# A change to a kernel

A Trainium2 kernel in raw Bass. Each change is traced through the code before it is run; then its result is given, and at the end why.

## The inputs

From the reference program:

~~~python
D_MODEL = 1024
BATCH = 1
SEQ = 512
DEPTH = 2
CHUNK = 64
N_MIXERS = 2
HEAD_SIZE = 64
N_HEADS = D_MODEL // HEAD_SIZE
D_FF = 4 * D_MODEL
CONV_WIDTH = 3
D_DECAY_LORA = 64
D_AAA_LORA = 64
D_MV_LORA = 32
D_GATE_LORA = 160
N_CONV_LAYERS = (DEPTH + 1) // 2
N_RWKV_LAYERS = DEPTH // 2
N_VRES = max(N_RWKV_LAYERS - 1, 0)
N_MOD = 6
NORM_EPS = 1e-6
GN_EPS = 64e-5
DEPTH_2 = 1
N_MEM = 256
RET_HEADS = 4
RET_DV = D_MODEL // 2 // RET_HEADS
RET_DK = RET_DV // 2
RET_QK_W = RET_HEADS * RET_DK
RET_V_W = RET_HEADS * RET_DV
DIFF_HEADS = 4
DIFF_DH = D_MODEL // 2 // DIFF_HEADS // 2
DIFF_DV = 2 * DIFF_DH
DIFF_QK_W = DIFF_HEADS * 2 * DIFF_DH
DIFF_V_W = DIFF_HEADS * DIFF_DV
MIX_W = RET_V_W + DIFF_V_W
IN_COLS = 2 * RET_QK_W + 2 * RET_V_W + 2 * DIFF_QK_W + DIFF_V_W
XATTN_HEADS = 4
XATTN_DH = D_MODEL // XATTN_HEADS
D_FF_2 = ((8 * D_MODEL // 3 + 127) // 128) * 128
RET_CHUNK = 128
Q_BLOCK = 128
ROPE_BASE = 10000.0
EPS = 1e-6
_drawn_inputs = setup_inputs
def setup_inputs(seed=0):
    out = dict(first_inputs(seed))
    for name, value in second_inputs(seed + 1).items():
        if name != "x":
            out[name + "_2"] = value
    return out
def setup_inputs(seed=0):
    import zlib
    import numpy as np
    out = dict(_drawn_inputs(seed))
    spreads = {}
    factors = {'rw_w1': 8.0,
     'rw_w2': 8.0,
     'rw_a0': 6.881,
     'rw_a1': 6.792,
     'rw_a2': 6.791,
     'rw_k_k': 2.892,
     'rw_ln_w': 6.559,
     'rw_ln_b': 8.0,
     'ffn1_norm_2': 6.202,
     'mix_norm_2': 3.218,
     'ret_out_norm_2': 8.0,
     'diff_lq1_2': 4.721,
     'diff_lk1_2': 8.0,
     'diff_out_norm_2': 25.355,
     'xattn_norm_2': 8.0,
     'mem_norm_2': 8.0,
     'ffn2_norm_2': 21.338,
     'final_norm_2': 8.016}
    for name, (base, spread) in spreads.items():
        noise = np.random.default_rng([zlib.crc32(name.encode()), seed]).standard_normal(out[name].shape)
        drawn = base * np.exp(spread * noise) if base else spread * noise
        out[name] = __import__('jax').numpy.asarray(drawn.astype(out[name].dtype))
    for name, factor in factors.items():
        out[name] = (out[name] * factor).astype(out[name].dtype)
    return out
~~~

## The kernel

This version passes the check below. Parts that the changes do not touch are left out, as marked.

~~~python
from contextlib import ExitStack
import math
from concourse import mybir
F32 = mybir.dt.float32
F32R = mybir.dt.float32r
U32 = mybir.dt.uint32
ALU = mybir.AluOpType
ACT = mybir.ActivationFunctionType
AX = mybir.AxisListType.X
MUL, ADD, SUB, MAXO = ALU.mult, ALU.add, ALU.subtract, ALU.max
VECS = ["g00", "g01", "g10", "g11", "final_g", "cw0", "cw1", "cw2",
        "mu0", "mu1", "mu2", "mu3", "mu4", "mu5", "w0", "a0", "k_k", "k_a", "r_k", "ln_w", "ln_b",
        "ffn1_norm", "mix_norm", "xattn_norm", "mem_norm", "ffn2_norm", "final_norm",
        "ret_norm", "diff_norm"]
VOFF = {n: 8 * i for i, n in enumerate(VECS)}
NRAW = 4
NSPLIT = 3
NADA = 6
AHEAD = 2
PROJ = [("cw_in", "k", 24, 8), ("cw_out", "m", 8, 8),
        ("mw1_0a", "k", 16, 8), ("mw2_0a", "m", 8, 16), ("mw1_0b", "k", 16, 8), ("mw2_0b", "m", 8, 16),
        ("wv", "k", 8, 8), ("dw1", "m", 1, 8), ("aw1", "m", 1, 8), ("aw2", "k", 8, 1),
# ... lines 23 to 28 left out
WIDE = {"k": 8, "h": 4}
def pieces():
    out = []
    for name, kind, nb, kc in PROJ:
        if kind != "m":
            w = min(WIDE[kind], nb)
            out += [(name, g, k, w) for g in range(nb // w) for k in range(kc)]
        else:
            out += [(name, b, k, min(8, kc - k)) for b in range(nb) for k in range(0, kc, 8)]
    return out
class Engines:
    def __init__(self, sems):
        self.sems = sems
        self.q = {n: [] for n in ("pe", "v", "a", "g", "sp")}
        self.count = {n: 0 for n in sems}
        self.seen = {n: {} for n in self.q}
    def emit(self, eng, fn, waits, sem=None, by=1):
        for s, v in flat(waits):
            if self.seen[eng].get(s, 0) < v:
                self.seen[eng][s] = v
                self.q[eng].append((None, self.sems[s], v))
        if sem is None:
            self.q[eng].append((fn, None, 0))
            return None
        self.count[sem] += by
        self.q[eng].append((fn, self.sems[sem], by))
        return (sem, self.count[sem])
    def play(self, name, eng):
        for fn, sem, v in self.q[name]:
            if fn is None:
                eng.wait_ge(sem, v)
            elif sem is None:
                fn(eng)
            else:
                fn(eng).then_inc(sem, v)
def flat(ts):
    out = []
    for t in ts:
        if t is None:
            continue
        if isinstance(t, tuple) and len(t) == 2 and isinstance(t[0], str):
            out.append(t)
        else:
            out += flat(t)
    return out
def build(nc, D, out):
    ctx = ExitStack()
    with ctx:
        def sb(name, shape, dt=F32):
            return ctx.enter_context(nc.sbuf_tensor(name, shape, dt))
        names = ["pe", "v", "a", "g", "out", "cst", "cx", "cb", "cd", "ck"] + [f"r{i}" for i in range(NRAW)] + \
                [f"d{i}" for i in range(NADA)] + [f"e{i}" for i in range(16)]
        sems = {n: ctx.enter_context(nc.semaphore("s_" + n)) for n in names}
        E = Engines(sems)
        ps = ctx.enter_context(nc.psum_tensor("ps", [128, 8, 512], F32))
        X = sb("X", [128, 8, 512])
        GH = sb("GH", [128, 2, 512])
# ... lines 86 to 88 left out
        ones = sb("ones", [128, 128])
# ... lines 90 to 98 left out
        stat = sb("stat", [128, 32])
        eps6 = sb("eps6", [128, 2])
        SQ = (nc.sbuf_base + 31) // 32 * 32
        RG = SQ + 8192
        WK = RG + 40960
        def at_(name, off, shape, dt=F32):
            return nc.alloc_sbuf_tensor_at(name, shape, dt, offset=off)
        sqa = at_("sqa", SQ, [128, 4, 512])
        sqt = [sqa[:, 0], sqa[:, 1]]
        acc, rstd = sqa[:, 2], sqa[:, 3]
# ... lines 109 to 111 left out
        HH = at_("HH", WK, [128, 8, 512], F32R)
        HL = at_("HL", WK + 16384, [128, 8, 512], F32R)
        HID = at_("HID", WK + 32768, [128, 2, 22, 512], F32R)
        tmp_ = at_("tmp", WK + 122880, [128, 4, 512])
# ... lines 116 to 118 left out
        HM = at_("HM", WK + 32768, [128, 2, 16, 512], F32R)
        cvt = at_("cvt", WK + 49152, [128, 2 * 528 + 2 * 512])
        HP = at_("HP", WK, [128, 8 * 513])
        MX = [[at_("M%d%s" % (i, n), WK + 16416 + 32768 * i + 16384 * j, [128, 8, 512], F32R) for j, n in enumerate("HL")]
              for i in range(2)]
        LR = at_("LR", WK + 16416, [128, 2, 8, 512])
        VY = at_("VY", WK + 49184, [128, 2, 8, 512])
        KVA = at_("KVA", WK + 81952, [128, 3, 8, 512])
        T64w = at_("T64w", WK + 131104, [128, 2, 512], F32R)
        T2 = at_("T2", WK + 131104, [128, 2, 512])
        T64a = at_("T64a", WK + 81952, [128, 2, 512], F32R)
        GHs = at_("GHs", WK + 49184, [128, 2, 2, 512], F32R)
# ... lines 131 to 136 left out
        MEM = at_("MEM", WK + 49152, [128, 8, 256])
        MNs = at_("MNs", WK + 57344, [128, 2, 8, 256], F32R)
        KTm = at_("KTm", WK + 73728, [128, 8, 256])
        VFm = at_("VFm", WK + 81920, [128, 8, 256])
        MV = at_("MV", WK + 90112, [128, 2, 1024])
        PTx = at_("PTx", WK + 98304, [128, 2, 2, 512])
        EBx = at_("EBx", WK + 106496, [128, 4, 256])
        tmp2 = at_("tmp2", WK + 112640, [128, 4, 512])
        OUT = at_("OUT", WK + 32768, [128, 8, 512])
        H = HP[:, :].rearrange("p (f t) -> p f t", t=513)
        H8 = HP[:, 0:4096].rearrange("p (f t) -> p f t", t=512)
        L, R = LR[:, 0], LR[:, 1]
        K, V, A = KVA[:, 0], KVA[:, 1], KVA[:, 2]
        def act(o, i, func, *w, scale=1.0, bias=0.0, accum=None):
            if accum is not None:
                return E.emit("a", lambda e: e.activation(o, i, func, bias=bias, scale=scale, accum_out=accum), w, "a")
            return E.emit("a", lambda e: e.activation(o, i, func, bias=bias, scale=scale), w, "a")
        def gtt(o, a, b, op, *w):
            return E.emit("g", lambda e: e.tensor_tensor(o, a, b, op), w, "g")
        def warm(func):
            return act(st[:, 7:8], eps6[:, 0:1], func, t_e0, ("a", E.count["a"]))
        def vcopy(o, i, *w):
            return E.emit("v", lambda e: e.tensor_copy(o, i), w, "v")
        def vtt(o, a, b, op, *w):
            return E.emit("v", lambda e: e.tensor_tensor(o, a, b, op), w, "v")
        def vts(o, a, s1, s2, op0, op1, *w):
            if op1 is None:
                return E.emit("v", lambda e: e.tensor_scalar(o, a, s1, None, op0), w, "v")
            return E.emit("v", lambda e: e.tensor_scalar(o, a, s1, s2, op0, op1), w, "v")
        def vstt(o, a, s, b, op0, op1, *w):
            return E.emit("v", lambda e: e.scalar_tensor_tensor(out=o, in0=a, scalar=s, in1=b, op0=op0, op1=op1), w, "v")
        def vrec(o, i, *w):
            return E.emit("v", lambda e: e.reciprocal(o, i), w, "v")
        def vset(o, val, *w):
            return E.emit("v", lambda e: e.memset(o, val), w, "v")
        def vpred(o, m, d, *w):
            return E.emit("v", lambda e: e.copy_predicated(o, m, d), w, "v")
        def vdot(junk, a, b, o, *w):
            return E.emit("v", lambda e: e.tensor_tensor_reduce(junk, a, b, 1.0, 0.0, MUL, ADD, o), w, "v")
        def vscan(o, d0, d1, *w):
            return E.emit("v", lambda e: e.tensor_tensor_scan(o, d0, d1, 0.0, MUL, ADD), w, "v")
        def vmax(o, i, *w):
            return E.emit("v", lambda e: e.tensor_reduce(o, i, AX, MAXO), w, "v")
        def mm(o, lhsT, rhs, start, stop, *w, inc=False):
            return E.emit("pe", lambda e: e.matmul(o, lhsT, rhs, start=start, stop=stop), w, "pe" if inc else None)
        def tr(o, i, *w, inc=False):
            return E.emit("pe", lambda e: e.transpose(o, i, ident[:, :]), w, "pe" if inc else None)
        def dma(eng, o, i, sem, *w):
            return E.emit(eng, lambda e: e.dma_start(o, i), w, sem, 16)
        bank_free = [[] for _ in range(8)]
# ... lines 187 to 189 left out
        def bank():
            while at["bank"] in busy:
                at["bank"] = (at["bank"] + 1) % 8
            b = at["bank"]
            at["bank"] = (b + 1) % 8
            return b
# ... lines 196 to 198 left out
        nx = {"dma": 0, "split": 0, "use": 0, "stop": [w[0] for w in want].index("gw2")}
        def ahead():
            while nx["split"] < min(nx["use"] + AHEAD + 1, nx["stop"]):
                u = nx["split"]
                s, r = u % NSPLIT, u % NRAW
                n = want[u][3] * 128
                while nx["dma"] <= u:
                    dma_piece()
                th = act(WHs[:, s, 0:n], raw_[:, r, 0:n], ACT.Copy, raw_t[u], spl_free[s])
                tl = vtt(WLs[:, s, 0:n], raw_[:, r, 0:n], WHs[:, s, 0:n].bitcast(F32), SUB, th)
                spl_t[u] = [th, tl]
                raw_free[r] = [tl]
                nx["split"] += 1
            while nx["dma"] < min(nx["split"] + NRAW, nx["stop"]):
                dma_piece()
        def dma_piece():
            u = nx["dma"]
            name, a_, k, n = want[u]
            src = D[name][a_, k] if kinds[name] != "m" else D[name][a_, :, 128 * k:128 * (k + n)]
            raw_t[u] = dma("sp", raw_[:, u % NRAW, 0:128 * n], src, f"r{u % NRAW}", raw_free[u % NRAW])
            nx["dma"] += 1
        kinds = {n: k for n, k, _, _ in PROJ}
        sizes = {n: (nb, kc) for n, _, nb, kc in PROJ}
        def piece(*key):
            u = nx["use"]
            assert want[u][0:3] == key, (want[u], key)
            ahead()
            nx["use"] += 1
            return u % NSPLIT, spl_t[u]
# ... lines 228 to 241 left out
        t_cst = [t_ab, dma("g", msk[:, :], D["msk"], "cd")]
# ... lines 243 to 245 left out
        t_e1 = vset(eps6[:, 1:2], 64e-5)
        def vc(name, f, w=1):
            return vec[:, VOFF[name] + f:VOFF[name] + f + w]
        t = act(sqt[0], cbc[:, 0:512], ACT.Sigmoid, t_c)
        t2 = act(sqt[1], cbc[:, 512:1024], ACT.Sigmoid, t_c)
        t_s = [vtt(cbc[:, 0:512], cbc[:, 0:512], sqt[0], MUL, t), vtt(cbc[:, 512:1024], cbc[:, 512:1024], sqt[1], MUL, t2)]
        sq_free = [t_s[0], t_s[1]]
        mod_t = {}
        def ada_step(n=1):
            for _ in range(n):
                u = at["ada"]
                if u >= 96:
                    return
                at["ada"] = u + 1
                s = u % NADA
                t = dma("g", ada[:, s], D["adaw"][u], f"d{s}", ada_free[s])
                tt = vdot(ada[:, s], ada[:, s], cbc, mod[:, u:u + 1], t, t_s)
                ada_free[s] = [tt]
                if u % 8 == 7:
                    mod_t[u // 8] = vtt(mod[:, u - 7:u + 1], mod[:, u - 7:u + 1], adab[:, u - 7:u + 1], ADD, tt, t_ab, t_cst)
        def md(layer, j, f):
            u = layer * 48 + j * 8 + f
            return mod[:, u:u + 1]
        sq_n = {"n": 0, "acc": None}
        def sumsq(src, first, *w, n=512):
            i = sq_n["n"] % 2
            sq_n["n"] += 1
            t = act(sqt[i][:, 0:n], src, ACT.Square, sq_free[i], w)
            if first:
                t = vcopy(acc[:, 0:n], sqt[i][:, 0:n], t, sq_n["acc"])
            else:
                t = vtt(acc[:, 0:n], acc[:, 0:n], sqt[i][:, 0:n], ADD, t, sq_n["acc"])
            sq_n["acc"] = t
            sq_free[i] = t
            return t
        rstd_read = {"t": []}
        def finish_norm(lhsT, count, eps, o, n=512, src=None, w=()):
            b = bank()
            t = mm(ps[:, b, 0:n], lhsT, acc[:, 0:n] if src is None else src, True, True,
                   sq_n["acc"], bank_free[b], t_one, t_cst, w, inc=True)
            if src is None:
                sq_n["acc"] = t
            ta = act(o, ps[:, b, 0:n], ACT.Sqrt, t, rstd_read["t"], t_e0, t_e1, scale=1.0 / count, bias=eps)
            bank_free[b] = [ta]
            return vrec(o, o, ta)
        def mm3(o, s, c, x, start, stop, *w, inc=False):
            hi, lo = x
            mm(o, WHs[:, s, c], hi, start, False, w)
            mm(o, WHs[:, s, c], lo, False, False)
            return mm(o, WLs[:, s, c], hi, False, stop, inc=inc)
        def proj(name, rhs, rhs_t, evac, n=512, each=None):
            nb, kc = sizes[name]
            if kinds[name] != "m":
                w = min(WIDE[kinds[name]], nb)
                for g in range(nb // w):
                    bs = [bank() for _ in range(w)]
                    busy.update(bs)
                    for k in range(kc):
                        s, tw = piece(name, g, k)
                        for m in range(w):
                            last = k == kc - 1
                            t = mm3(ps[:, bs[m], 0:n], s, slice(128 * m, 128 * m + 128), rhs(k), k == 0, last,
                                    tw, rhs_t[k], bank_free[bs[m]] if k == 0 else None, inc=last or m == w - 1)
                            if last:
                                bank_free[bs[m]] = [t]
                        spl_free[s] = [t]
                        if each:
                            each()
                    busy.difference_update(bs)
                    for m in range(w):
                        t_m = bank_free[bs[m]][0]
                        bank_free[bs[m]] = evac(g * w + m, ps[:, bs[m], 0:n], t_m)
            else:
                for m in range(nb):
                    b = bank()
                    for k0 in range(0, kc, 8):
                        s, tw = piece(name, m, k0)
                        k1 = min(kc, k0 + 8)
                        for k in range(k0, k1):
                            t = mm3(ps[:, b, 0:n], s, slice(128 * (k - k0), 128 * (k - k0) + 128), rhs(k), k == 0,
                                    k == kc - 1, tw, rhs_t[k], bank_free[b] if k == 0 else None, inc=k == k1 - 1)
                        spl_free[s] = [t]
                        if each:
                            each()
                    bank_free[b] = evac(m, ps[:, b, 0:n], t)
            return t
        for f in range(8):
            tq = sumsq(X[:, f], f == 0, t_x)
        x_t = [t_x] * 8
        h_free = []
        def modulated(layer, j, gname, full=False):
            nonlocal h_free
            warm(ACT.Sqrt)
            tr_ = finish_norm(ones[:, :], 1024.0, eps6[:, 0:1], rstd)
            hs = []
            first = (layer, j) == (0, 0)
            if not first:
                tc = vstt(coef[:, 0:8], mod[:, layer * 48 + (j + 1) * 8:layer * 48 + (j + 2) * 8], 1.0,
                          vc(gname, 0, 8), ADD, MUL, mod_t[layer * 6 + j + 1], t_cst, h_free)
            for f in range(8):
                if first:
                    for u in (8 + f, f):
                        t = vdot(ada1[:, u], ada1[:, u], cbc, mod[:, u:u + 1], ada1_t[u], t_s)
                        mod_t[u // 8] = vtt(mod[:, u:u + 1], mod[:, u:u + 1], adab[:, u:u + 1], ADD, t, t_ab, t_cst)
                    tc = vstt(coef[:, f:f + 1], mod[:, 8 + f:9 + f], 1.0, vc(gname, f), ADD, MUL, mod_t[1])
                if full:
                    t = vstt(H[:, f, 1:513], X[:, f], coef[:, f:f + 1], rstd, MUL, MUL, tr_, tc, x_t[f], h_free)
                    hs.append(act(H[:, f, 1:513], H[:, f, 1:513], ACT.Identity, t, mod_t[layer * 6 + j],
                                  bias=md(layer, j, f)))
                    continue
                i = f % 2
                t = vstt(sqt[i], X[:, f], coef[:, f:f + 1], rstd, MUL, MUL, tr_, tc, x_t[f], sq_free[i])
                th = act(HH[:, f], sqt[i], ACT.Identity, t, mod_t[layer * 6 + j], h_free, bias=md(layer, j, f))
                tl = vstt(HL[:, f], sqt[i], md(layer, j, f), HH[:, f].bitcast(F32), ADD, SUB, th)
                sq_free[i] = tl
                hs.append([th, tl])
            rstd_read["t"] = hs[-1] if not full else t
            return hs
        def split(hi, lo, x, t, *w, eng="v"):
            th = act(hi, x, ACT.Copy, t, w)
            if eng == "v":
                return [th, vtt(lo, x, hi.bitcast(F32), SUB, th, w)]
            return [th, gtt(lo, x, hi.bitcast(F32), SUB, th, w)]
        def plain_norm(gname, n=512, src=X, hi=HH, lo=HL, w=None):
            tr_ = finish_norm(ones[:, :], 1024.0, eps6[:, 0:1], rstd[:, 0:n], n)
            hs = []
            for f in range(8):
                i = f % 2
                t = vstt(sqt[i][:, 0:n], src[:, f, 0:n], vc(gname, f), rstd[:, 0:n], MUL, MUL, tr_, x_t[f], w, t_cst,
                         sq_free[i])
                r = split(hi[:, f], lo[:, f], sqt[i][:, 0:n], t, w)
                sq_free[i] = r[1]
                hs.append(r)
            rstd_read["t"] = hs[-1]
            return hs
        def residual(gate, extra, last=True):
            def evac(m, p, t):
                if m == 0 and last:
                    warm(ACT.Sqrt)
                t1 = vstt(X[:, m], p, gate(m), X[:, m], MUL, ADD, t, x_t[m], extra)
                x_t[m] = t1
                if last:
                    sumsq(X[:, m], m == 0, t1)
                return [t1]
            return evac
        hs = modulated(0, 0, "g00")
        cg = [cvt[:, 512 * i:512 * i + 512] for i in range(2)]
        cv = [tmp_[:, i] for i in range(4)]
        uu = [cvt[:, 1024 + 528 * i:1024 + 528 * i + 514] for i in range(2)]
        cgf = [[], []]
        up = [vset(u[:, 0:2], 0.0) for u in uu]
        uf = [[], []]
        cvf = [[] for _ in range(4)]
        z_t = [None] * 8
        h = lambda k: (HH[:, k], HL[:, k])
        hm = lambda k: (HM[:, 0, k], HM[:, 1, k])
        hid = lambda k: (HID[:, 0, k], HID[:, 1, k])
        keep = {}
        def conv_evac(n, p, t):
            j, what = n // 3, n % 3
            i, c = j % 2, j % 4
            if what == 0:
                keep["c"] = act(cg[i], p, ACT.Copy, t, cgf[i])
                return [keep["c"]]
            if what == 1:
                t1 = vtt(uu[i][:, 2:514], cg[i], p, MUL, t, keep["c"], uf[i])
                cgf[i] = [t1]
                t2 = vts(cv[c], uu[i][:, 0:512], vc("cw0", j), None, MUL, None, t1, up, cvf[c])
                t3 = vstt(cv[c], uu[i][:, 1:513], vc("cw1", j), cv[c], MUL, ADD, t2)
                keep["z"] = vstt(cv[c], uu[i][:, 2:514], vc("cw2", j), cv[c], MUL, ADD, t3)
                uf[i] = [keep["z"]]
                return [t1]
            t1 = vtt(cv[c], cv[c], p, MUL, t, keep["z"])
            z_t[j] = split(HM[:, 0, j], HM[:, 1, j], cv[c], t1)
            cvf[c] = z_t[j]
            return [t1]
        t = proj("cw_in", h, hs, conv_evac, each=ada_step)
        h_free = [t]
        proj("cw_out", hm, z_t, residual(lambda m: md(0, 2, m), mod_t[2]))
        tmf = [[z_t] for _ in range(4)]
        def mlp(layer, each=None):
            nonlocal h_free
            hs = modulated(layer, 3, "g%d1" % layer)
            for half in range(2):
                hid_t = [None] * 16
                def up_evac(nb, p, t):
                    i = nb % 4
                    t1 = act(tmp_[:, i], p, ACT.Relu, t, tmf[i])
                    th = act(HM[:, 0, nb], tmp_[:, i], ACT.Square, t1)
                    t2 = vtt(tmp_[:, i], tmp_[:, i], tmp_[:, i], MUL, th)
                    tl = vtt(HM[:, 1, nb], tmp_[:, i], HM[:, 0, nb].bitcast(F32), SUB, t2)
                    hid_t[nb] = [th, tl]
                    tmf[i] = [tl]
                    return [t1]
                x = "%d%s" % (layer, "ab"[half])
                t = proj("mw1_" + x, h, hs, up_evac, each=each)
                h_free = [t]
                g = residual(lambda m: md(layer, 5, m), mod_t.get(6 * layer + 5, []), half == 1)
                t = proj("mw2_" + x, hm, hid_t, gate_late(g, layer), each=each)
            return t
        def gate_late(g, layer):
            def evac(m, p, t):
                return g(m, p, [t, mod_t[6 * layer + 5]])
            return evac
        t_prev = mlp(0, ada_step)
        assert at["ada"] == 96
        hs = modulated(1, 0, "g10", True)
        t_xout = dma("g", D["x_keep"], X[:, :, :], "ck", x_t)
        pad = vset(H[:, :, 0:1], 0.0, t_prev)
        for i in range(6):
            t_omu = vts(omu[:, 8 * i:8 * i + 8], vc("mu%d" % i, 0, 8), -1.0, 1.0, MUL, ADD, t_cst)
        xm_free = [[t_prev], [t_prev]]
        xm = lambda i: (lambda k: (MX[i][0][:, k], MX[i][1][:, k]))
# ... lines 459 to 461 left out
        def mix(mu, i, ts):
            for f in range(8):
                j = f % 4
                ta = act(m4[j], H[:, f, 1:513], ACT.Identity, hs[f], t_omu, m4f[j],
                         scale=omu[:, 8 * mu + f:8 * mu + f + 1])
                tb = vstt(m4[j], H[:, f, 0:512], vc("mu%d" % mu, f), m4[j], MUL, ADD, ta, hs[f], pad)
                r = split(MX[i][0][:, f], MX[i][1][:, f], m4[j], tb, xm_free[i], eng="gv"[f % 2])
                m4f[j] = [r]
                ts[f] = r
                mix_read[:] = [tb]
                yield
        gh_free = []
        def small_evac(func, hi, lo, toks, mul=1.0):
            def f(nb, p, t):
                t1 = act(GH[:, nb], p, func, t, gh_free)
                toks.append(t1)
                if hi is not None:
                    toks[-1] = split(hi, lo, GH[:, nb], t1, t_prev)
                    gh_free[:] = toks[-1]
                return [t1]
            return f
        def sig_evac(dst, bias, toks, w):
            def f(nb, p, t):
                toks[nb] = act(dst[:, nb], p, ACT.Sigmoid, t, w, t_cst, bias=vc(bias, nb))
                return [toks[nb]]
            return f
        def copy_evac(dst, toks, w):
            def f(nb, p, t):
                if nb % 2:
                    toks[nb] = act(dst[:, nb], p, ACT.Copy, t, w)
                else:
                    toks[nb] = vcopy(dst[:, nb], p, t, w)
                return [toks[nb]]
            return f
        def chain(*gs):
            for g in gs:
                yield from g
        def steps(g, n):
            for _ in range(n):
                next(g, None)
        m_t = [[None] * 8 for _ in range(6)]
        tw, ta_, gk = [], [], []
# ... lines 504 to 522 left out
        SC = -math.exp(-0.5)
# ... lines 524 to 526 left out
        def temp():
            i = tp_n[0] % 5
            tp_n[0] += 1
            return i, tp[i]
        cmask = acc
        t1 = vset(cmask, 1.0, m4f[2])
        t_cm = vset(cmask[:, 0:512:128], 0.0, t1)
        VT = VY[:, 0].rearrange("p a t -> p (a t)").rearrange("p (c n) -> p c n", c=4)
        YT = VY[:, 1]
# ... lines 536 to 558 left out
        def norms(f):
# ... lines 560 to 575 left out
            kk_t[f] = [a_t[f], l_t[f]]
        def in_turn(gens, wide):
            live, gens = [], list(gens)
            while live or gens:
                if gens and len(live) < wide:
                    live.append(gens.pop(0))
                for x in list(live):
                    if next(x, "end") == "end":
                        live.remove(x)
                yield
        work = chain(in_turn([decays(f) for f in range(8)], 2), in_turn([norms(f) for f in range(8)], 3))
        def r_evac(nb, p, t):
            while e_t[nb] is None:
                next(work)
            r_t[nb] = vtt(R[:, nb], p, X[:, nb], MUL, t, e_t[nb], t_kdone)
            return [r_t[nb]]
        t_r = proj("wr", xm(1), m_t[0], r_evac, each=lambda: next(work, None))
        for _ in work:
# ... lines 594 to 596 left out
        nb = lambda i, n=512: nb_[:, 512 * i:512 * i + n]
# ... lines 598 to 600 left out
        S = nb(18)
        U = sqa[:, 2:4].rearrange("p a t -> p (a t)")
        XF = X[:, :, :].rearrange("p f t -> p (f t)")
# ... lines 604 to 606 left out
        def gset(o, *w):
            return E.emit("g", lambda e: e.memset(o, 0.0), w, "g")
# ... lines 609 to 619 left out
        def turn_v():
            for f in range(8):
                b = bank()
                for c in range(4):
                    t = tr(ps[:, b, 128 * c:128 * c + 128], V[:, f, 128 * c:128 * c + 128], v_t[f], bank_free[b],
                           inc=c == 3)
                v_t[f] = t
                t = act(VT[:, :, 128 * f:128 * f + 128], ps[:, b].rearrange("p (c n) -> p c n", c=4), ACT.Copy, t, t_r)
                bank_free[b] = [t]
                vt_t[f] = t
                if f % 4 == 3:
                    yield
# ... lines 632 to 644 left out
        def four_tr(dst, x, *w):
            b = bank()
            for j in range(4):
                t = tr(ps[:, b, 128 * j:128 * j + 128], x[:, 128 * j:128 * j + 128], w, bank_free[b], inc=j == 3)
            t = act(dst, ps[:, b], ACT.Copy, t)
            bank_free[b] = [t]
            return t
# ... lines 652 to 654 left out
        def group(c, g):
# ... lines 656 to 660 left out
            T = Ym[:, g].rearrange("p j t -> p (j t)")
# ... lines 662 to 843 left out
        after = [("v", E.count["v"]), ("a", E.count["a"]), ("pe", E.count["pe"])]
        for i in range(NSPLIT):
            spl_free[i] = list(after)
        o_t = [None] * 8
        g4 = [sqa[:, i] for i in range(4)]
        g4f = [[after] for _ in range(4)]
        def group_norm(f):
            i = f % 4
            b = bank()
            t = mm(ps[:, b], bones[:, :], YT[:, f], True, True, y_t, bank_free[b], inc=True)
            busy.add(b)
            yield
            busy.remove(b)
            t = vstt(YT[:, f], ps[:, b], -1.0 / 64, YT[:, f], MUL, ADD, t)
            bank_free[b] = [t]
            t1 = act(g4[i], YT[:, f], ACT.Square, t, g4f[i])
            b = bank()
            t2 = mm(ps[:, b], bones[:, :], g4[i], True, True, t1, bank_free[b], inc=True)
            busy.add(b)
            yield
            busy.remove(b)
            t3 = act(g4[i], ps[:, b], ACT.Sqrt, t2, t_e1, scale=1.0 / 64, bias=eps6[:, 1:2])
            bank_free[b] = [t3]
            yield
            t4 = vrec(g4[i], g4[i], t3)
            t5 = vstt(YT[:, f], YT[:, f], vc("ln_w", f), g4[i], MUL, MUL, t4, t1)
            g4f[i] = [t5]
            o_t[f] = vstt(YT[:, f], YT[:, f], vc("ln_b", f), V[:, f], ADD, ADD, t5)
        for _ in in_turn([group_norm(f) for f in range(8)], 4):
            pass
        sq_free[:] = [g4f[0], g4f[1]]
        sq_n["acc"] = g4f[2]
        rstd_read["t"] = g4f[3]
        ghs = [split(GHs[:, 0, j], GHs[:, 1, j], GH[:, j], gk, after) for j in range(2)]
        def gate_evac(nb, p, t):
            t1 = vtt(YT[:, nb], YT[:, nb], p, MUL, t, o_t[nb])
            o_t[nb] = split(MX[0][0][:, nb], MX[0][1][:, nb], YT[:, nb], t1, after)
            return [t1]
        proj("gw2", lambda k: (GHs[:, 0, k], GHs[:, 1, k]), ghs, gate_evac)
        proj("w_o", xm(0), o_t, residual(lambda m: md(1, 2, m), mod_t[8]))
        h_free = [x_t[7]]
        tmf = [[after] for _ in range(4)]
        t_prev = mlp(1)
        tr_ = finish_norm(ones[:, :], 1024.0, eps6[:, 0:1], rstd)
        for f in range(8):
            x_t[f] = vstt(X[:, f], X[:, f], vc("final_g", f), rstd, MUL, MUL, tr_, x_t[f], t_cst)
            sumsq(X[:, f], f == 0, x_t[f])
        rstd_read["t"] = x_t[7]
        def ffn(n, gname):
            nonlocal h_free, t_prev
            warm(ACT.Sqrt)
            hs = plain_norm(gname, w=h_free)
            warm(ACT.Sigmoid)
            sg = [tmp_[:, i] for i in range(4)]
            sgf = [[t_prev] for _ in range(4)]
            hid_t = [None] * 22
            keep = {"base": 0}
            def evac(nb, p, t):
                j, i = keep["base"] + nb // 2, (nb // 2) % 4
                if nb % 2 == 0:
                    t1 = act(sg[i], p, ACT.Sigmoid, t, sgf[i])
                    keep[j] = vtt(sg[i], sg[i], p, MUL, t1)
                    return [keep[j]]
                t1 = vtt(sg[i], sg[i], p, MUL, t, keep[j])
                hid_t[j] = split(HID[:, 0, j], HID[:, 1, j], sg[i], t1, t_prev)
                sgf[i] = hid_t[j]
                return [t1]
            proj("f%dgu" % n, h, hs, evac)
            keep["base"] = 20
            h_free = [proj("f%dgux" % n, h, hs, evac)]
            t_prev = proj("f%dd" % n, hid, hid_t, residual(lambda m: 0.5, None))
        ffn(1, "ffn1_norm")
        warm(ACT.Sqrt)
        hs = plain_norm("mix_norm", w=h_free)
        P = lambda k: Pq[:, k]
        p_t = [None] * 24
        dec = att[:, 0:2048].rearrange("p (h t) -> p h t", h=4)
        rot = att[:, 2048:3072].rearrange("p (h t) -> p h t", h=2)
        perm = att[:, 3072:3200]
        lq = att[:, 3200:3456]
        t_at = dma("sp", att[:, 0:3200], D["att"], "cst", t_prev, h_free)
        t_at = dma("sp", lq, D["lq"], "cst", t_prev)
        def p_evac(nb, p, t):
            if nb % 2:
                p_t[nb] = act(P(nb), p, ACT.Copy, t, t_prev)
            else:
                p_t[nb] = vcopy(P(nb), p, t, t_prev)
            return [p_t[nb]]
        h_free = [proj("w_in", h, hs, p_evac)]
        lqj = att[:, 3456:3584]
        ta = vdot(lqj[:, 0:64], lq[:, 0:64], lq[:, 64:128], st[:, 0:1], t_at)
        tb = vdot(lqj[:, 64:128], lq[:, 128:192], lq[:, 192:256], st[:, 1:2], t_at)
        ta = act(st[:, 2:4], st[:, 0:2], ACT.Exp, ta, tb)
        ta = vtt(st[:, 4:5], st[:, 3:4], st[:, 2:3], SUB, ta)
        t_lam = vts(st[:, 4:5], st[:, 4:5], -(0.8 - 0.6 * math.exp(-0.3 * 0)), None, ADD, None, ta)
        for k in range(4):
            b = bank()
            t = mm(ps[:, b], perm, P(k), True, True, p_t[k], t_at, bank_free[b], inc=True)
            t1 = vtt(sqt[k % 2], ps[:, b], rot[:, 1], MUL, t, sq_free[k % 2])
            bank_free[b] = [t1]
# ... lines 944 to 957 left out
        O = lambda k: (HH[:, k], HL[:, k])
        o_t = [None] * 8
# ... lines 960 to 962 left out
        def then():
            while late:
                late.pop(0)()
        def head_norm(o_bank, t, fin):
            i = sq_n["n"] % 2
            sq_n["n"] += 1
            t1 = act(sqt[i], ps[:, o_bank], ACT.Square, t, sq_free[i])
            sq_free[i] = t1
            def rest():
                b = free_bank(obs.values())
                t2 = mm(ps[:, b], ones[:, :], sqt[i], True, True, t1, bank_free[b], inc=True)
                t3 = act(sqt[i], ps[:, b], ACT.Sqrt, t2, scale=1.0 / 128, bias=eps6[:, 0:1])
                bank_free[b] = [t3]
                sq_free[i] = fin(sqt[i], vrec(sqt[i], sqt[i], t3))
            late.append(rest)
# ... lines 978 to 984 left out
        def ret_scores(n):
            hh, q = items[n]
            pp = slice(64 * (hh % 2), 64 * (hh % 2) + 64)
            w = 512 - 128 * q
            b = free_bank(obs.values())
            t = mm(ps[:, b, 0:w], P(2 + hh // 2)[pp, 128 * q:128 * q + 128], P(hh // 2)[pp, 128 * q:512], True, True,
                   p_t[hh // 2], p_t[2 + hh // 2], bank_free[b], inc=True)
            i = n % 4
            t = vtt(pb_[i][:, 0:w], ps[:, b, 0:w], dec[:, hh, 0:w], MUL, t, pf[i], t_at)
            bank_free[b] = [t]
            sc_t[n] = t
        def free_bank(busy):
            b = bank()
            while b in busy:
                b = bank()
            return b
# ... lines 1001 to 1015 left out
                def fin(r, t4, hh=hh, ob=obs[hh]):
                    t5 = vstt(r, ps[:, ob], vc("ret_norm", hh), r, MUL, MUL, t4)
                    bank_free[ob] = [t5]
                    t6 = vtt(r, r, P(8 + hh), MUL, t5, p_t[8 + hh])
                    o_t[hh] = split(HH[:, hh], HL[:, hh], r, t6, h_free)
                    del obs[hh]
                    return o_t[hh]
                head_norm(obs[hh], t, fin)
        EB = [P(4 + i) for i in range(4)] + [P(20 + i) for i in range(4)]
# ... lines 1025 to 1078 left out
                def fin(r, t4, hh=hh, ob=ob):
                    t5 = vstt(r, ps[:, ob], vc("diff_norm", hh), r, MUL, MUL, t4)
                    bank_free[ob] = [t5]
                    t6 = vts(r, r, 1.0 - (0.8 - 0.6 * math.exp(-0.3 * 0)), None, MUL, None, t5)
                    o_t[4 + hh] = split(HH[:, 4 + hh], HL[:, 4 + hh], r, t6, h_free)
                    del obs[hh]
                    return o_t[4 + hh]
# ... lines 1086 to 1088 left out
        h_free = [t]
        t_prev = [t, atf, ("g", E.count["g"]), ("v", E.count["v"]), ("a", E.count["a"])]
        t_m = dma("sp", MEM[:, :, :], D["memT"], "cx", t_prev)
        hs = plain_norm("xattn_norm", w=h_free)
        q_t = [None] * 8
        kv_t = [None] * 16
        ms = []
# ... lines 1096 to 1110 left out
        memory = mem_norm()
        h_free = [proj("wq", h, hs, copy_evac(Qx, q_t, t_prev), each=lambda: next(memory, None))]
        for _ in memory:
            pass
        def kv_evac(nb, p, t):
            o = KTm[:, nb] if nb < 8 else VFm[:, nb - 8]
            kv_t[nb] = act(o, p, ACT.Copy, t, t_prev) if nb % 2 else vcopy(o, p, t, t_prev)
            return [kv_t[nb]]
        proj("wkv", lambda k: (MNs[:, 0, k], MNs[:, 1, k]), ms, kv_evac, n=256)
        mv_t = []
        for k in range(8):
            b = bank()
            for c in range(2):
                t = tr(ps[:, b, 128 * c:128 * c + 128], VFm[:, k, 128 * c:128 * c + 128], kv_t[8 + k], bank_free[b], inc=c == 1)
            t = act(MV[:, :, 128 * k:128 * k + 128], q2(ps[:, b, 0:256]), ACT.Copy, t, t_prev)
            bank_free[b] = [t]
            mv_t.append(t)
        ptf = [[t_prev], [t_prev]]
        ebf = [[t_prev] for _ in range(4)]
# ... lines 1130 to 1146 left out
        for n, (hh, i) in enumerate(items):
# ... lines 1148 to 1157 left out
            if i == 3:
                for e in range(2):
                    b = bank()
                    for j in range(2):
                        t = mm(ps[:, b], MV[:, j, 256 * hh + 128 * e:256 * hh + 128 * e + 128], PTx[:, hh % 2, j], j == 0, j == 1,
                               evs[hh], mv_t, bank_free[b], inc=j == 1)
                    k = 2 * hh + e
                    th = act(HH[:, k], ps[:, b], ACT.Copy, t, h_free)
                    o_t[k] = [th, vtt(HL[:, k], ps[:, b], HH[:, k].bitcast(F32), SUB, th)]
                    bank_free[b] = [o_t[k][1]]
                ptf[hh % 2] = [t]
        t = proj("wo", O, o_t, residual(lambda m: 1.0, None))
        h_free = [t]
        t_prev = [t, ("g", E.count["g"]), ("v", E.count["v"]), ("a", E.count["a"])]
        ffn(2, "ffn2_norm")
        tr_ = finish_norm(ones[:, :], 1024.0, eps6[:, 0:1], rstd)
        for f in range(8):
            t = vstt(OUT[:, f], X[:, f], vc("final_norm", f), rstd, MUL, MUL, tr_, x_t[f], t_prev)
            t_out = dma("sp", out[:, f, :], OUT[:, f], "out", t)
        E.emit("sp", lambda e: e.nop(), [t_out])
        block = ctx.enter_context(nc.Block())
        @block.sync
        def _(eng):
            E.play("sp", eng)
        @block.gpsimd
        def _(eng):
            E.play("g", eng)
        @block.scalar
        def _(eng):
            E.play("a", eng)
        @block.vector
        def _(eng):
            E.play("v", eng)
        @block.tensor
        def _(eng):
            E.play("pe", eng)
def kernel(**inp):
# ... lines 1195 to 1199 left out
    def blocks(w, m=128):
        K, N = w.shape
        return w.reshape(K // 128, 128, N // m, m).transpose(2, 1, 0, 3).reshape(N // m, 128, K // 128 * m)
    def feat(v):
        return v.reshape(-1, 128).T
# ... lines 1205 to 1221 left out
    def kpieces(w, per=8):
        K, N = w.shape
        return w.reshape(K // 128, 128, N // (128 * per), 128 * per).transpose(2, 0, 1, 3)
    def woven(*ws):
        K = ws[0].shape[0]
        return np.stack([w.reshape(K, -1, 128) for w in ws], axis=2).reshape(K, -1)
    def padded(w, K, N):
        out = np.zeros((K, N), w.dtype)
        out[0:w.shape[0], 0:w.shape[1]] = w
        return out
# ... lines 1232 to 1285 left out
    for n, v in d.items():
        v = np.ascontiguousarray(v)
        arrays["in_" + n] = v
        D[n] = nc.dram_tensor("in_" + n, v.shape, mb.dt.from_np(v.dtype), kind="ExternalInput").ap()
    D["x_keep"] = nc.dram_tensor("x_keep", (128, 8, 512), mb.dt.float32, kind="Internal").ap()
    o = nc.dram_tensor("out_dram", (128, 8, 512), mb.dt.float32, kind="ExternalOutput").ap()
# ... lines 1292 to 1296 left out
~~~

## The check

Each version is built for the chip and then run in the instruction-level simulator with its race detector on. The run must end, and the outputs must be finite and agree with the reference within bounds. A version can fail by a data race, a semaphore race, a deadlock, NaN or inf, wrong values, a read of memory that it has not written, or a refusal by the build. The simulator fills memory that was never written with NaN and refuses most reads of bytes that still belong to an earlier tile.

## Change 1, to the kernel above

~~~diff
--- before.py
+++ after.py
@@ -142,6 +142,7 @@
         PTx = at_("PTx", WK + 98304, [128, 2, 2, 512])
         EBx = at_("EBx", WK + 106496, [128, 4, 256])
         tmp2 = at_("tmp2", WK + 112640, [128, 4, 512])
+        OX = [at_("OXH", WK + 49152, [128, 8, 512], F32R), at_("OXL", WK + 114688, [128, 8, 512], F32R)]
         OUT = at_("OUT", WK + 32768, [128, 8, 512])
         H = HP[:, :].rearrange("p (f t) -> p f t", t=513)
         H8 = HP[:, 0:4096].rearrange("p (f t) -> p f t", t=512)
@@ -334,10 +335,13 @@
         x_t = [t_x] * 8
         h_free = []
         def modulated(layer, j, gname, full=False):
-            nonlocal h_free
+            hs = [None] * 8
+            for _ in modulate(layer, j, gname, full, hs):
+                pass
+            return hs
+        def modulate(layer, j, gname, full, hs):
             warm(ACT.Sqrt)
             tr_ = finish_norm(ones[:, :], 1024.0, eps6[:, 0:1], rstd)
-            hs = []
             first = (layer, j) == (0, 0)
             if not first:
                 tc = vstt(coef[:, 0:8], mod[:, layer * 48 + (j + 1) * 8:layer * 48 + (j + 2) * 8], 1.0,
@@ -350,17 +354,18 @@
                     tc = vstt(coef[:, f:f + 1], mod[:, 8 + f:9 + f], 1.0, vc(gname, f), ADD, MUL, mod_t[1])
                 if full:
                     t = vstt(H[:, f, 1:513], X[:, f], coef[:, f:f + 1], rstd, MUL, MUL, tr_, tc, x_t[f], h_free)
-                    hs.append(act(H[:, f, 1:513], H[:, f, 1:513], ACT.Identity, t, mod_t[layer * 6 + j],
-                                  bias=md(layer, j, f)))
+                    hs[f] = act(H[:, f, 1:513], H[:, f, 1:513], ACT.Identity, t, mod_t[layer * 6 + j],
+                                bias=md(layer, j, f))
+                    yield
                     continue
                 i = f % 2
                 t = vstt(sqt[i], X[:, f], coef[:, f:f + 1], rstd, MUL, MUL, tr_, tc, x_t[f], sq_free[i])
                 th = act(HH[:, f], sqt[i], ACT.Identity, t, mod_t[layer * 6 + j], h_free, bias=md(layer, j, f))
                 tl = vstt(HL[:, f], sqt[i], md(layer, j, f), HH[:, f].bitcast(F32), ADD, SUB, th)
                 sq_free[i] = tl
-                hs.append([th, tl])
+                hs[f] = [th, tl]
+                yield
             rstd_read["t"] = hs[-1] if not full else t
-            return hs
         def split(hi, lo, x, t, *w, eng="v"):
             th = act(hi, x, ACT.Copy, t, w)
             if eng == "v":
@@ -378,7 +383,8 @@
                 hs.append(r)
             rstd_read["t"] = hs[-1]
             return hs
-        def residual(gate, extra, last=True):
+        later = {}
+        def residual(gate, extra, last=True, follow=None):
             def evac(m, p, t):
                 if m == 0 and last:
                     warm(ACT.Sqrt)
@@ -386,14 +392,27 @@
                 x_t[m] = t1
                 if last:
                     sumsq(X[:, m], m == 0, t1)
+                if follow:
+                    gains, w = follow
+                    th = act(HH[:, m], X[:, m], ACT.Identity, t1, w, h_free, scale=gains[:, m:m + 1])
+                    tl = vstt(HL[:, m], X[:, m], gains[:, m:m + 1], HH[:, m].bitcast(F32), MUL, SUB, th)
+                    later[m] = [th, tl]
+                    x_t[m] = [t1, tl]
                 return [t1]
             return evac
-        hs = modulated(0, 0, "g00")
+        hs = [None] * 8
+        norm0 = modulate(0, 0, "g00", False, hs)
+        next(norm0)
+        ahead()
+        next(norm0)
+        def first_each():
+            if next(norm0, "end") == "end":
+                ada_step()
         cg = [cvt[:, 512 * i:512 * i + 512] for i in range(2)]
         cv = [tmp_[:, i] for i in range(4)]
         uu = [cvt[:, 1024 + 528 * i:1024 + 528 * i + 514] for i in range(2)]
         cgf = [[], []]
-        up = [vset(u[:, 0:2], 0.0) for u in uu]
+        up = []
         uf = [[], []]
         cvf = [[] for _ in range(4)]
         z_t = [None] * 8
@@ -405,6 +424,8 @@
             j, what = n // 3, n % 3
             i, c = j % 2, j % 4
             if what == 0:
+                if j == 0:
+                    up.extend(vset(u[:, 0:2], 0.0) for u in uu)
                 keep["c"] = act(cg[i], p, ACT.Copy, t, cgf[i])
                 return [keep["c"]]
             if what == 1:
@@ -419,11 +440,11 @@
             z_t[j] = split(HM[:, 0, j], HM[:, 1, j], cv[c], t1)
             cvf[c] = z_t[j]
             return [t1]
-        t = proj("cw_in", h, hs, conv_evac, each=ada_step)
+        t = proj("cw_in", h, hs, conv_evac, each=first_each)
         h_free = [t]
-        proj("cw_out", hm, z_t, residual(lambda m: md(0, 2, m), mod_t[2]))
+        proj("cw_out", hm, z_t, residual(lambda m: md(0, 2, m), mod_t[2]), each=ada_step)
         tmf = [[z_t] for _ in range(4)]
-        def mlp(layer, each=None):
+        def mlp(layer, each=None, second=None):
             nonlocal h_free
             hs = modulated(layer, 3, "g%d1" % layer)
             for half in range(2):
@@ -440,11 +461,14 @@
                 x = "%d%s" % (layer, "ab"[half])
                 t = proj("mw1_" + x, h, hs, up_evac, each=each)
                 h_free = [t]
-                g = residual(lambda m: md(layer, 5, m), mod_t.get(6 * layer + 5, []), half == 1)
-                t = proj("mw2_" + x, hm, hid_t, gate_late(g, layer), each=each)
+                g = residual(lambda m: md(layer, 5, m), mod_t.get(6 * layer + 5, []), half == 1,
+                             second if half else None)
+                t = proj("mw2_" + x, hm, hid_t, gate_late(g, layer, second and half), each=each)
             return t
-        def gate_late(g, layer):
+        def gate_late(g, layer, second=False):
             def evac(m, p, t):
+                if second:
+                    return both(g, m, p, t)
                 return g(m, p, [t, mod_t[6 * layer + 5]])
             return evac
         t_prev = mlp(0, ada_step)
@@ -869,12 +893,14 @@
             t5 = vstt(YT[:, f], YT[:, f], vc("ln_w", f), g4[i], MUL, MUL, t4, t1)
             g4f[i] = [t5]
             o_t[f] = vstt(YT[:, f], YT[:, f], vc("ln_b", f), V[:, f], ADD, ADD, t5)
-        for _ in in_turn([group_norm(f) for f in range(8)], 4):
-            pass
+        for n, _ in enumerate(in_turn([group_norm(f) for f in range(8)], 4)):
+            if n == 4:
+                ghs = [split(GHs[:, 0, j], GHs[:, 1, j], GH[:, j], gk, after) for j in range(2)]
+            if n == 6:
+                ahead()
         sq_free[:] = [g4f[0], g4f[1]]
         sq_n["acc"] = g4f[2]
         rstd_read["t"] = g4f[3]
-        ghs = [split(GHs[:, 0, j], GHs[:, 1, j], GH[:, j], gk, after) for j in range(2)]
         def gate_evac(nb, p, t):
             t1 = vtt(YT[:, nb], YT[:, nb], p, MUL, t, o_t[nb])
             o_t[nb] = split(MX[0][0][:, nb], MX[0][1][:, nb], YT[:, nb], t1, after)
@@ -883,38 +909,75 @@
         proj("w_o", xm(0), o_t, residual(lambda m: md(1, 2, m), mod_t[8]))
         h_free = [x_t[7]]
         tmf = [[after] for _ in range(4)]
-        t_prev = mlp(1)
-        tr_ = finish_norm(ones[:, :], 1024.0, eps6[:, 0:1], rstd)
-        for f in range(8):
-            x_t[f] = vstt(X[:, f], X[:, f], vc("final_g", f), rstd, MUL, MUL, tr_, x_t[f], t_cst)
-            sumsq(X[:, f], f == 0, x_t[f])
-        rstd_read["t"] = x_t[7]
-        def ffn(n, gname):
+        fg1 = stat[:, 0:8]
+        t_fg = vtt(fg1, vc("final_g", 0, 8), vc("ffn1_norm", 0, 8), MUL, t_cst)
+        acc2, r1 = T2[:, 0], T2[:, 1]
+        sq2 = {"t": after}
+        def both(g, m, p, t):
+            out = g(m, p, t)
+            t2 = act(r1, X[:, m], ACT.Square, x_t[m], sq2["t"], scale=vc("final_g", m))
+            if m == 0:
+                sq2["t"] = vcopy(acc2, r1, t2)
+            else:
+                sq2["t"] = vtt(acc2, acc2, r1, ADD, t2)
+            return out
+        t_prev = mlp(1, None, (fg1, [t_fg, after]))
+        def last_norm():
+            nonlocal t_prev
+            t = finish_norm(ones[:, :], 1024.0, eps6[:, 0:1], r1, w=sq2["t"])
+            b = bank()
+            t2 = mm(ps[:, b], ones[:, :], acc2, True, True, sq2["t"], bank_free[b], inc=True)
+            t1 = vtt(rstd, r1, r1, MUL, t, rstd_read["t"])
+            t1 = vtt(rstd, rstd, ps[:, b], MUL, t2, t1)
+            bank_free[b] = [t1]
+            t1 = act(rstd, rstd, ACT.Sqrt, t1, scale=1.0 / 1024, bias=eps6[:, 0:1])
+            t1 = vrec(rstd, rstd, t1)
+            t_r = vtt(rstd, rstd, r1, MUL, t1)
+            rstd_read["t"] = t_r
+            for f in range(8):
+                x_t[f] = vstt(X[:, f], X[:, f], vc("final_g", f), r1, MUL, MUL, t_r, x_t[f])
+            return [t_r, x_t[7]]
+        def ffn(n, t_r):
             nonlocal h_free, t_prev
-            warm(ACT.Sqrt)
-            hs = plain_norm(gname, w=h_free)
-            warm(ACT.Sigmoid)
-            sg = [tmp_[:, i] for i in range(4)]
-            sgf = [[t_prev] for _ in range(4)]
+            hs = [later[m] for m in range(8)]
+            pr = [tmp_[:, i] for i in range(4)] + [T2[:, 0], T2[:, 1], GH[:, 0], GH[:, 1]]
+            prf = [[t_prev, t_r] for _ in range(8)]
+            sgf = [[sq_free[0], sq_free[1]], [sq_free[0], sq_free[1]]]
             hid_t = [None] * 22
             keep = {"base": 0}
             def evac(nb, p, t):
-                j, i = keep["base"] + nb // 2, (nb // 2) % 4
-                if nb % 2 == 0:
-                    t1 = act(sg[i], p, ACT.Sigmoid, t, sgf[i])
-                    keep[j] = vtt(sg[i], sg[i], p, MUL, t1)
-                    return [keep[j]]
-                t1 = vtt(sg[i], sg[i], p, MUL, t, keep[j])
-                hid_t[j] = split(HID[:, 0, j], HID[:, 1, j], sg[i], t1, t_prev)
-                sgf[i] = hid_t[j]
-                return [t1]
+                j, e = keep["base"] + nb // 2, nb % 2
+                i = 2 * (j % 4) + e
+                keep[j, e] = vtt(pr[i], p, rstd, MUL, t, prf[i], t_r)
+                if e == 1:
+                    a_, b_, c_ = pr[i - 1], pr[i], sqt[j % 2]
+                    t1 = act(c_, a_, ACT.Sigmoid, keep[j, 0], sgf[j % 2])
+                    t2 = gtt(a_, a_, c_, MUL, t1)
+                    sgf[j % 2] = [t2]
+                    waiting.append((j, i, a_, b_, t2, keep[j, 1]))
+                    if len(waiting) > 1:
+                        finish()
+                return [keep[j, e]]
+            waiting = []
+            def finish():
+                j, i, a_, b_, t2, t1 = waiting.pop(0)
+                t3 = vtt(b_, b_, a_, MUL, t2, t1)
+                prf[i - 1] = [t3]
+                hid_t[j] = split(HID[:, 0, j], HID[:, 1, j], b_, t3, t_prev)
+                prf[i] = hid_t[j]
+            warm(ACT.Sigmoid)
             proj("f%dgu" % n, h, hs, evac)
             keep["base"] = 20
             h_free = [proj("f%dgux" % n, h, hs, evac)]
-            t_prev = proj("f%dd" % n, hid, hid_t, residual(lambda m: 0.5, None))
-        ffn(1, "ffn1_norm")
-        warm(ACT.Sqrt)
-        hs = plain_norm("mix_norm", w=h_free)
+            while waiting:
+                finish()
+            rstd_read["t"] = [keep[21, 1]]
+            sq_free[:] = [sgf, sgf]
+            nxt = (vc("mix_norm", 0, 8), t_cst) if n == 1 else None
+            t_prev = proj("f%dd" % n, hid, hid_t, residual(lambda m: 0.5, None, follow=nxt))
+        ffn(1, last_norm())
+        t_rs = finish_norm(ones[:, :], 1024.0, eps6[:, 0:1], rstd)
+        hs = [later[m] for m in range(8)]
         P = lambda k: Pq[:, k]
         p_t = [None] * 24
         dec = att[:, 0:2048].rearrange("p (h t) -> p h t", h=4)
@@ -924,12 +987,10 @@
         t_at = dma("sp", att[:, 0:3200], D["att"], "cst", t_prev, h_free)
         t_at = dma("sp", lq, D["lq"], "cst", t_prev)
         def p_evac(nb, p, t):
-            if nb % 2:
-                p_t[nb] = act(P(nb), p, ACT.Copy, t, t_prev)
-            else:
-                p_t[nb] = vcopy(P(nb), p, t, t_prev)
+            p_t[nb] = vtt(P(nb), p, rstd, MUL, t, t_rs, t_prev)
             return [p_t[nb]]
         h_free = [proj("w_in", h, hs, p_evac)]
+        rstd_read["t"] = p_t[23]
         lqj = att[:, 3456:3584]
         ta = vdot(lqj[:, 0:64], lq[:, 0:64], lq[:, 64:128], st[:, 0:1], t_at)
         tb = vdot(lqj[:, 64:128], lq[:, 128:192], lq[:, 192:256], st[:, 1:2], t_at)
@@ -1116,7 +1177,7 @@
             o = KTm[:, nb] if nb < 8 else VFm[:, nb - 8]
             kv_t[nb] = act(o, p, ACT.Copy, t, t_prev) if nb % 2 else vcopy(o, p, t, t_prev)
             return [kv_t[nb]]
-        proj("wkv", lambda k: (MNs[:, 0, k], MNs[:, 1, k]), ms, kv_evac, n=256)
+        t_kv = proj("wkv", lambda k: (MNs[:, 0, k], MNs[:, 1, k]), ms, kv_evac, n=256)
         mv_t = []
         for k in range(8):
             b = bank()
@@ -1162,14 +1223,14 @@
                         t = mm(ps[:, b], MV[:, j, 256 * hh + 128 * e:256 * hh + 128 * e + 128], PTx[:, hh % 2, j], j == 0, j == 1,
                                evs[hh], mv_t, bank_free[b], inc=j == 1)
                     k = 2 * hh + e
-                    th = act(HH[:, k], ps[:, b], ACT.Copy, t, h_free)
-                    o_t[k] = [th, vtt(HL[:, k], ps[:, b], HH[:, k].bitcast(F32), SUB, th)]
+                    th = act(OX[0][:, k], ps[:, b], ACT.Copy, t, t_kv)
+                    o_t[k] = [th, vtt(OX[1][:, k], ps[:, b], OX[0][:, k].bitcast(F32), SUB, th)]
                     bank_free[b] = [o_t[k][1]]
                 ptf[hh % 2] = [t]
-        t = proj("wo", O, o_t, residual(lambda m: 1.0, None))
-        h_free = [t]
+        t = proj("wo", lambda k: (OX[0][:, k], OX[1][:, k]), o_t,
+                 residual(lambda m: 1.0, None, follow=(vc("ffn2_norm", 0, 8), t_cst)))
         t_prev = [t, ("g", E.count["g"]), ("v", E.count["v"]), ("a", E.count["a"])]
-        ffn(2, "ffn2_norm")
+        ffn(2, finish_norm(ones[:, :], 1024.0, eps6[:, 0:1], rstd))
         tr_ = finish_norm(ones[:, :], 1024.0, eps6[:, 0:1], rstd)
         for f in range(8):
             t = vstt(OUT[:, f], X[:, f], vc("final_norm", f), rstd, MUL, MUL, tr_, x_t[f], t_prev)
~~~

### Trace

1. Hunks in order.
 - `OX`: two F32R tiles at WK+49152 and WK+114688.
 - `modulated` becomes the generator `modulate`, filling `hs[f]`.
 - `residual` gains `follow`, writing HH/HL and `later`.
 - The first norm is interleaved with `cw_in`; the `up` memsets move; `cw_out` gets `each=ada_step`.
 - `mlp`/`gate_late` take `second`.
 - `ghs` and an `ahead()` move into the group_norm loop.
 - `fg1` in stat, `acc2, r1` in T2, then `both`, `last_norm` and a new `ffn` using tmp_, T2, GH, sqt.
 - `p_evac` scales by rstd.
 - Cross-attention output goes to OX; `wo` follows into HH/HL.

2. Is each `hs[k]` filled before `proj` reads `rhs_t[k]`? Two `next(norm0)` calls fill f=0,1. `first_each` after k=0 fills f=2, after k=1 f=3, after k=5 f=7; after k=6 the generator ends and sets `rstd_read`. At k=2 the entry exists, at k=7 too. `cw_in` holds eight banks in `busy`, and `bank()` would spin for ever then, but `finish_norm` runs in the first `next`, before that. Filled in time.

3. Does `ahead()` after f=0 reuse a split slot? `use`=0 gives u=0,1,2 in slots 0,1,2. `piece` at use=1 adds u=3 in slot 0, after `spl_free[0]` is set by piece 0. No reuse too early.

4. Are the ada columns ready? `modulate` handles u=0..15, so the remaining ones start at 16. Of 24 calls in `cw_in`, six advance norm0 and 18 run `ada_step`, giving 34; `mod_t[2]` (u=23) exists when `residual(... mod_t[2])` is built. `cw_out` has 8 pieces, giving 42, so `mod_t[4]` (u=39) exists for `modulated(0, 3)`. After `mw1_0a` the count is 58, past 47. The 64 calls of mlp reach 96. The assert holds.

5. The `up` memsets now come at n=0, once norm0 is exhausted, and `t2` waits on `up`. `cg`'s first write waits on the PE token, which follows `hs[7]`. Both orders are closed.

6. `follow` writes HH[:,m] on ScalarE while mw2_1b runs on PE. Its `h_free` is read at call time, and holds the mw1_1b token. The Trainium skill's TensorE page says matmuls complete in program order, so that token covers all HH reads. In ffn, `h_free = [proj("f%dgux"...)]` precedes `f%dd`. For `wo`, `h_free` is the wq token and `wo` itself reads OX. `x_t[m] = [t1, tl]` covers both reads of X, since `tl` waits `th`.

7. `second and half`: layer 1 half 0 gives 0, half 1 gives 1; layer 0 gives None. `both` drops the explicit `mod_t[11]`, yet `residual` carries it as `extra`. `both` squares X into r1 after `sq2["t"]`; the v accumulate waits `t2`. T2 is WK+131104..135200, above tmp_ (ends 131072) and KVA (ends 131104). Its first write waits `after`.

8. `last_norm` algebra: r1 = 1/rms(x), acc2 = sum of (x·g)². Then rstd = r1²·sum, sqrt(/1024+eps), reciprocal, times r1. HH holds x·g·ffn1_norm, so multiplying the projection by rstd gives the second norm exactly. X is rewritten after `t_r`, which follows both PE sums and so all the Square reads. `fg1` is written on v after `t_cst` and read with `t_fg` waited. Other users of stat stand in left-out lines.

9. ffn buffers: i = 2*(j%4)+e. j=0 uses pr 0,1; j=1 uses 2,3 and then finishes j=0; j=4 returns to 0,1, whose prf holds j=0's `t3` and hid tokens. j=20 maps to 0,1, and j=21 to 2,3; `while waiting` finishes 21 before `f%dd`. `c_` = sqt[j%2]: the Sigmoid waits the previous gtt on it. gtt has SBUF operands only, legal on GpSimd. pr 5 is r1: its last reader is `x_t[7]`, inside `t_r`. pr 4 is acc2, read by the matmul behind `t_r`. GH was last read by `ghs`, which leads through gw2 to `t_prev`.

10. rstd reuse: `rstd_read["t"] = [keep[21, 1]]` is the last v read, and `finish_norm` waits on it before ScalarE writes. `sq_free[:] = [sgf, sgf]` orders sumsq behind both gtts. In w_in, p_evac waits `t_rs`; p_t[23] closes its reads. All 24 blocks, V and gates included, previously came from a normalised input, so scaling all of them is right.

11. group_norm loop: generators start one a round and need four calls, so f=7 ends at round 10; n=4 and n=6 both occur, and `ghs` is defined. GHs (49184..57376) overlays VT, not YT (65568 on) nor V, so writing it mid-loop hits nothing group_norm reads. `ahead()` at n=6 uses `spl_free` = after; `piece("gw2")` needs the same stop value already set, and no printed line between changes it.

12. OX: OXH 49152..65536 overlays MEM and half of MNs; `t_kv` follows all MNs reads on PE, and the MEM reads that feed `ms`. KTm starts at 73728. OXL 114688..131072 overlays tmp2 from its second tile (112640+2048) and tmp_. Does x_scores use tmp2? Those lines are left out, as are mem_norm's. A use in mem_norm leads to `ms` and hence `t_kv`. The printed attention buffers, PTx (ends 106496) and EBx (ends 110592), stay clear. tmp_ is free since ffn(1), behind its `t_prev`. No printed line contradicts the placement.

13. ffn(2) writes HID over OXH, and tmp_ over OXL, after `t_prev`, which holds the wo token and all counts. OUT waits the `f2d` token. HH, written by follow, is read once `later[m]` arrives.

14. No printed fault remains. The riskiest new access is the OXL write over tmp2, closed for the norm's use by `t_kv` and open only through unseen lines. The next is the HH write in `follow`, closed by `h_free`. The forecast is a pass.

Verdict before the run: it passes the check (chance of passing: 79 in 100).

### Result

The version passed the check.

## Why change 1 passed

A near version failed with a data race:

~~~text
RaceCondition: Single-core race (core 0)
WRITE(cvt_61) without proper synchronization with prior op WRITE(ada1_59) that updates s_e5 to 16, but this WRITE only waited on s_e5 >= 0. The prior op is SDMA packets on HWDGE queue of SP (qSPDynamicHW) engines 0,1,2,3,4,5,6,7,8,9,10,11,12,13,14,15 (#20 on engine 0).
Prior Instruction I-114 :  SP DMACopy out=[dt.float32@ada1_59_set+5120:[[16384, 128], [1, 1024]]] in=[dt.float32@in_adaw_set+655360:[[1024, 128], [1, 1024]]] queue=qSPDynamicHW mode=Copy oob_is_err=True cce_op=AluOpType.bypass single_packet=False ant_dge_precooked=True  update:S[s_e5]+=16
[cut]
~~~

From that version to this one:

~~~diff
--- before.py
+++ after.py
@@ -413,5 +413,5 @@
         uu = [cvt[:, 1024 + 528 * i:1024 + 528 * i + 514] for i in range(2)]
         cgf = [[], []]
-        up = [vset(u[:, 0:2], 0.0) for u in uu]
+        up = []
         uf = [[], []]
         cvf = [[] for _ in range(4)]
@@ -425,4 +425,6 @@
             i, c = j % 2, j % 4
             if what == 0:
+                if j == 0:
+                    up.extend(vset(u[:, 0:2], 0.0) for u in uu)
                 keep["c"] = act(cg[i], p, ACT.Copy, t, cgf[i])
                 return [keep["c"]]
~~~

The easiest place to break is the start of the first block. Unrolling the norm into `norm0` leaves only f=0 and 1 done before `cw_in`, so VectorE has then waited only for ada1 columns 8, 0, 9 and 1. The near version still ran `up = [vset(u[:, 0:2], 0.0) for u in uu]` there. Its message names a write to `cvt` against the DMA into `ada1` that raises `s_e5`, with "only waited on s_e5 >= 0". The offset 5120 is column 5, which is read only at f=5. The address of `ada1` is left out; the overlap comes from the message.

This version issues the memsets in `conv_evac` under `if j == 0:`. Group 0 calls `first_each` eight times before any evac: six calls fill f=2 to 7 and the seventh ends the generator. By then every `vdot(ada1[:, u], ...)`, each waiting on `ada1_t[u]`, stands earlier on the VectorE queue. The memsets thus follow the waits for all 16 columns. `t2` still waits on `up`. ScalarE's `cg` write waits on the PE token, which follows `hs[7]`.

The deciding rule is the checker's: a write over a DMA destination must be ordered after that DMA's completion. The Trainium skill's DMA page agrees that only the full 16 means the data has landed.

The trace in hindsight. Step 5 decided this point: it placed the memsets at n=0 "once norm0 is exhausted", backed by the count in step 2. It never named `ada1` or its DMAs, so it gave the order without the hazard that the order removes. Step 14 ranked the OXL write as the riskiest access and missed this one. Step 4 rests on a starting ada count of 16, step 8 on unseen users of stat, step 11 on an unseen change of the stop value, and step 12 on the left-out x_scores and mem_norm. The pass settles these doubts for the simulator only: the assert held and no race was reported on OX or stat. For the chip they are not run.

To carry over. When a prologue is turned into a generator and interleaved with later work, list the DMA waits it used to finish first, and check every write left behind it for buffers that overlay those DMA destinations.
